# Moving the key eviction and its gain from VectorE to ScalarE in the latent-attention pair loop

A Trainium2 kernel in raw Bass, reviewed for correctness before it was run.

## The reference

~~~python
import jax, jax.numpy as jnp
from jax import lax
import numpy as np
import math
D_MODEL = 2048
BATCH = 1
SEQ = 256
DEPTH = 2
CHUNK = 64
QBLOCK = 128
N_A_LAYERS = DEPTH // 2
N_B_LAYERS = DEPTH - N_A_LAYERS
EXPAND = 2
W_A = EXPAND * D_MODEL
POOL_WINDOWS = (2, 4, 8, 16)
N_POOL_GROUPS = len(POOL_WINDOWS)
G_A = W_A // N_POOL_GROUPS
N_HEADS = 16
QK_NOPE = 128
QK_ROPE = 64
QK_HEAD = QK_NOPE + QK_ROPE
V_HEAD = 128
KV_LORA = 512
Q_LORA = 512
W_B = N_HEADS * V_HEAD
ROPE_THETA = 10000.0
EPS = 1e-6
def rmsnorm(x, g):
    x32 = x.astype(jnp.float32)
    r = x32 * lax.rsqrt(jnp.mean(x32 * x32, axis=-1, keepdims=True) + EPS)
    return (r * g.astype(jnp.float32)).astype(x.dtype)
def rope_tables(positions):
    inv = ROPE_THETA ** (-jnp.arange(0, QK_ROPE, 2, dtype=jnp.float32) / QK_ROPE)
    ang = positions.astype(jnp.float32)[..., None] * inv
    return jnp.cos(ang), jnp.sin(ang)
def apply_rope(t, cos, sin):
    c = cos[:, :, None, :].astype(t.dtype)
    s = sin[:, :, None, :].astype(t.dtype)
    t1, t2 = t[..., : QK_ROPE // 2], t[..., QK_ROPE // 2:]
    return jnp.concatenate([t1 * c - t2 * s, t2 * c + t1 * s], axis=-1)
def qk_norm_rope(t, g, cos, sin):
    t = rmsnorm(t, g)
    return jnp.concatenate([t[..., :QK_NOPE], apply_rope(t[..., QK_NOPE:], cos, sin)], axis=-1)
def causal_mean_pool(u, w):
    B, S, C = u.shape
    u32 = u.astype(jnp.float32)
    c0 = jnp.concatenate([jnp.zeros((B, 1, C), jnp.float32), jnp.cumsum(u32, axis=1)], axis=1)
    padded = jnp.pad(c0, ((0, 0), (w - 1, 0), (0, 0)))
    window_sum = c0[:, 1:] - padded[:, :S]
    count = jnp.minimum(jnp.arange(1, S + 1, dtype=jnp.float32), float(w))
    return (window_sum / count[None, :, None]).astype(u.dtype)
def pool_mixer_layer(x, norm_g, w_in, w_group, scale, w_out):
    B, S, _ = x.shape
    h = rmsnorm(x, norm_g)
    proj = h @ w_in
    u, gate = proj[..., :W_A], proj[..., W_A:]
    u = u.reshape(B, S, N_POOL_GROUPS, G_A)
    pooled = jnp.stack(
        [causal_mean_pool(u[:, :, gi], w) - u[:, :, gi] for gi, w in enumerate(POOL_WINDOWS)],
        axis=2)
    y = jnp.einsum('bsgc,gcd->bsgd', pooled, w_group).reshape(B, S, W_A) * scale
    y = y * jax.nn.silu(gate)
    return x + y @ w_out
def shared_kv(x, kv_norm_g, kv_w_a, kv_latent_g, kv_w_b, k_norm_g, cos, sin):
    B, S, _ = x.shape
    h = rmsnorm(x, kv_norm_g)
    ckv = h @ kv_w_a
    c, k_rope = ckv[..., :KV_LORA], ckv[..., KV_LORA:]
    c = rmsnorm(c, kv_latent_g)
    kv = (c @ kv_w_b).reshape(B, S, N_HEADS, QK_NOPE + V_HEAD)
    k_nope, v = kv[..., :QK_NOPE], kv[..., QK_NOPE:]
    k_rope = jnp.broadcast_to(k_rope[:, :, None, :], (B, S, N_HEADS, QK_ROPE))
    k = qk_norm_rope(jnp.concatenate([k_nope, k_rope], axis=-1), k_norm_g, cos, sin)
    return k, v
def chunk_causal_attention(q, k, v):
    S = q.shape[1]
    scale = QK_HEAD ** -0.5
    outs = []
    for i in range(S // QBLOCK):
        q0, k_end = i * QBLOCK, (i + 1) * QBLOCK
        s = jnp.einsum('bqhd,bkhd->bhqk', q[:, q0:k_end], k[:, :k_end],
                       preferred_element_type=jnp.float32) * scale
        q_chunk = (q0 + jnp.arange(QBLOCK)) // CHUNK
        k_chunk = jnp.arange(k_end) // CHUNK
        mask = k_chunk[None, :] <= q_chunk[:, None]
        s = jnp.where(mask[None, None], s, -1e30)
        p = jax.nn.softmax(s, axis=-1).astype(v.dtype)
        outs.append(jnp.einsum('bhqk,bkhd->bqhd', p, v[:, :k_end]))
    return jnp.concatenate(outs, axis=1)
def mla_layer(x, k, v, norm_g, w_in, q_latent_g, w_q_b, q_norm_g, w_out, cos, sin):
    B, S, _ = x.shape
    h = rmsnorm(x, norm_g)
    proj = h @ w_in
    q_lat, gate = proj[..., :Q_LORA], proj[..., Q_LORA:]
    q = (rmsnorm(q_lat, q_latent_g) @ w_q_b).reshape(B, S, N_HEADS, QK_HEAD)
    q = qk_norm_rope(q, q_norm_g, cos, sin)
    o = chunk_causal_attention(q, k, v).reshape(B, S, W_B)
    return x + (o * jax.nn.silu(gate)) @ w_out
def first_inputs(seed: int = 0) -> dict:
    key = jax.random.key(seed)
    ks = jax.random.split(key, 24)
    f32 = jnp.float32
    def w(k, shape, fan_in):
        return jax.random.normal(k, shape, f32) * (fan_in ** -0.5)
    def gain(k, shape):
        return 1.0 + 0.02 * jax.random.normal(k, shape, f32)
    x = jax.random.normal(ks[0], (BATCH, SEQ, D_MODEL), f32)
    offsets = jax.random.randint(ks[1], (BATCH,), 0, 64, dtype=jnp.int32) * CHUNK
    positions = (offsets[:, None] + jnp.arange(SEQ, dtype=jnp.int32)[None, :]).astype(jnp.int32)
    return {
        "x": x,
        "positions": positions,
        "a_norm_g": gain(ks[2], (N_A_LAYERS, D_MODEL)),
        "a_w_in": w(ks[3], (N_A_LAYERS, D_MODEL, 2 * W_A), D_MODEL),
        "a_w_group": w(ks[4], (N_A_LAYERS, N_POOL_GROUPS, G_A, G_A), G_A),
        "a_scale": gain(ks[5], (N_A_LAYERS, W_A)),
        "a_w_out": w(ks[6], (N_A_LAYERS, W_A, D_MODEL), W_A),
        "kv_norm_g": gain(ks[7], (D_MODEL,)),
        "kv_w_a": w(ks[8], (D_MODEL, KV_LORA + QK_ROPE), D_MODEL),
        "kv_latent_g": gain(ks[9], (KV_LORA,)),
        "kv_w_b": w(ks[10], (KV_LORA, N_HEADS * (QK_NOPE + V_HEAD)), KV_LORA),
        "k_norm_g": gain(ks[11], (QK_HEAD,)),
        "b_norm_g": gain(ks[12], (N_B_LAYERS, D_MODEL)),
        "b_w_in": w(ks[13], (N_B_LAYERS, D_MODEL, Q_LORA + W_B), D_MODEL),
        "b_q_latent_g": gain(ks[14], (N_B_LAYERS, Q_LORA)),
        "b_w_q_b": w(ks[15], (N_B_LAYERS, Q_LORA, N_HEADS * QK_HEAD), Q_LORA),
        "b_q_norm_g": gain(ks[16], (N_B_LAYERS, QK_HEAD)),
        "b_w_out": w(ks[17], (N_B_LAYERS, W_B, D_MODEL), W_B),
    }
def first_block(x, positions, a_norm_g, a_w_in, a_w_group, a_scale, a_w_out,
              kv_norm_g, kv_w_a, kv_latent_g, kv_w_b, k_norm_g,
              b_norm_g, b_w_in, b_q_latent_g, b_w_q_b, b_q_norm_g, b_w_out):
    cos, sin = rope_tables(positions)
    k = v = None
    for layer in range(DEPTH):
        if layer < N_A_LAYERS:
            x = pool_mixer_layer(x, a_norm_g[layer], a_w_in[layer], a_w_group[layer],
                                 a_scale[layer], a_w_out[layer])
        else:
            if layer == N_A_LAYERS:
                k, v = shared_kv(x, kv_norm_g, kv_w_a, kv_latent_g, kv_w_b, k_norm_g, cos, sin)
            j = layer - N_A_LAYERS
            x = mla_layer(x, k, v, b_norm_g[j], b_w_in[j], b_q_latent_g[j], b_w_q_b[j],
                          b_q_norm_g[j], b_w_out[j], cos, sin)
    return x
DEPTH_2 = 1
HEAD_DIM = 64
A_HEADS = 16
A_KV_HEADS = 2
WINDOW = 128
BLOCK = 128
B_HEADS = 16
KV_RANK = 256
IDX_HEADS = 16
IDX_DIM = 64
TOPK_MAX = 256
NUM_BUCKETS = 32
MAX_DISTANCE = 128
D_FF = 5632
CONV_WIDTH = 3
NEG_INF = -1e30
IDX_SCALE = IDX_DIM ** -0.5 * IDX_HEADS ** -0.5
MIX_WIDTH = (A_HEADS + B_HEADS) * HEAD_DIM
A_Q = A_HEADS * HEAD_DIM
A_KV = A_KV_HEADS * HEAD_DIM
B_Q = B_HEADS * HEAD_DIM
I_Q = IDX_HEADS * IDX_DIM
IN_WIDTH = A_Q + 2 * A_KV + B_Q + KV_RANK + I_Q + IDX_DIM + IDX_HEADS
SPLIT_POINTS = (
    A_Q,
    A_Q + A_KV,
    A_Q + 2 * A_KV,
    A_Q + 2 * A_KV + B_Q,
    A_Q + 2 * A_KV + B_Q + KV_RANK,
    A_Q + 2 * A_KV + B_Q + KV_RANK + I_Q,
    A_Q + 2 * A_KV + B_Q + KV_RANK + I_Q + IDX_DIM,
)
def rms_norm(x, g):
    xf = x.astype(jnp.float32)
    y = xf * lax.rsqrt(jnp.mean(xf * xf, axis=-1, keepdims=True) + EPS)
    return (y * g.astype(jnp.float32)).astype(x.dtype)
def rel_bucket(dist):
    n = jnp.maximum(dist, 0)
    max_exact = NUM_BUCKETS // 2
    nf = jnp.maximum(n, 1).astype(jnp.float32)
    large = max_exact + (jnp.log(nf / max_exact) / math.log(MAX_DISTANCE / max_exact)
                         * (NUM_BUCKETS - max_exact)).astype(jnp.int32)
    large = jnp.minimum(large, NUM_BUCKETS - 1)
    return jnp.where(n < max_exact, n, large)
def swa_attention(q, k, v, sinks, rel_table):
    Bsz, T, H, D = q.shape
    nblk = T // BLOCK
    G = H // A_KV_HEADS
    qb = q.reshape(Bsz, nblk, BLOCK, A_KV_HEADS, G, D)
    pad = ((0, 0), (BLOCK, 0), (0, 0), (0, 0))
    kp = jnp.pad(k, pad).reshape(Bsz, nblk + 1, BLOCK, A_KV_HEADS, D)
    vp = jnp.pad(v, pad).reshape(Bsz, nblk + 1, BLOCK, A_KV_HEADS, D)
    kb = jnp.concatenate([kp[:, :-1], kp[:, 1:]], axis=2)
    vb = jnp.concatenate([vp[:, :-1], vp[:, 1:]], axis=2)
    s = jnp.einsum('bnqkgd,bnskd->bnkgqs', qb, kb).astype(jnp.float32) * (D ** -0.5)
    i = jnp.arange(BLOCK, dtype=jnp.int32)[:, None]
    j = jnp.arange(2 * BLOCK, dtype=jnp.int32)[None, :]
    dist = i + BLOCK - j
    in_window = (dist >= 0) & (dist < WINDOW)
    key_pos = jnp.arange(nblk, dtype=jnp.int32)[:, None, None] * BLOCK - BLOCK + j[None]
    valid = in_window[None] & (key_pos >= 0)
    bias = jnp.transpose(rel_table[rel_bucket(dist)], (2, 0, 1))
    bias = bias.reshape(A_KV_HEADS, G, BLOCK, 2 * BLOCK).astype(jnp.float32)
    s = jnp.where(valid[None, :, None, None], s + bias[None, None], NEG_INF)
    sink = sinks.astype(jnp.float32).reshape(A_KV_HEADS, G)[None, None, :, :, None, None]
    m = jnp.maximum(jnp.max(s, axis=-1, keepdims=True), sink)
    e = jnp.exp(s - m)
    p = e / (jnp.sum(e, axis=-1, keepdims=True) + jnp.exp(sink - m))
    o = jnp.einsum('bnkgqs,bnskd->bnqkgd', p.astype(v.dtype), vb)
    return o.reshape(Bsz, T, H * D)
def dsa_attention(q, c_kv, w_uk, w_uv, q_idx, k_idx, w_idx, rel_table):
    Bsz, T, H, D = q.shape
    nblk = T // BLOCK
    topk = min(TOPK_MAX, T // 4)
    scale = D ** -0.5
    key_pos = jnp.arange(T, dtype=jnp.int32)
    def one_block(blk):
        start = blk * BLOCK
        qpos = start + jnp.arange(BLOCK, dtype=jnp.int32)
        qi = lax.dynamic_slice_in_dim(q_idx, start, BLOCK, axis=1)
        wi = lax.dynamic_slice_in_dim(w_idx, start, BLOCK, axis=1)
        qb = lax.dynamic_slice_in_dim(q, start, BLOCK, axis=1)
        dots = jnp.einsum('bqhd,bsd->bqhs', qi, k_idx).astype(jnp.float32)
        index_score = jnp.einsum('bqh,bqhs->bqs', wi.astype(jnp.float32),
                                 jax.nn.relu(dots)) * IDX_SCALE
        causal = key_pos[None, :] <= qpos[:, None]
        index_score = jnp.where(causal[None], index_score, NEG_INF)
        _, sel = lax.top_k(index_score, topk)
        c_sel = jax.vmap(lambda ck, ix: ck[ix])(c_kv, sel)
        q_lat = jnp.einsum('bqhd,hrd->bqhr', qb, w_uk)
        s = jnp.einsum('bqhr,bqkr->bqhk', q_lat, c_sel).astype(jnp.float32) * scale
        dist = qpos[None, :, None] - sel
        bias = jnp.moveaxis(rel_table[rel_bucket(dist)], -1, 2).astype(jnp.float32)
        s = jnp.where((dist >= 0)[:, :, None, :], s + bias, NEG_INF)
        p = jax.nn.softmax(s, axis=-1).astype(c_sel.dtype)
        o_lat = jnp.einsum('bqhk,bqkr->bqhr', p, c_sel)
        o = jnp.einsum('bqhr,hrd->bqhd', o_lat, w_uv)
        return o.reshape(Bsz, BLOCK, H * D)
    out = lax.map(one_block, jnp.arange(nblk, dtype=jnp.int32))
    return jnp.transpose(out, (1, 0, 2, 3)).reshape(Bsz, T, H * D)
def conv_ffn(h, w_up, conv_w, conv_b, w_down):
    u, g = jnp.split(h @ w_up, 2, axis=-1)
    u = lax.conv_general_dilated(
        u, conv_w[:, None, :], window_strides=(1,), padding=((CONV_WIDTH - 1, 0),),
        dimension_numbers=('NWC', 'WIO', 'NWC'), feature_group_count=D_FF) + conv_b
    return (jax.nn.silu(u) * g) @ w_down
def second_inputs(seed: int = 0) -> dict:
    key = jax.random.key(seed)
    ks = jax.random.split(key, 20)
    f32 = jnp.float32
    nrm = lambda k, shape, s: jax.random.normal(k, shape, f32) * s
    return {
        "x": nrm(ks[0], (BATCH, SEQ, D_MODEL), 1.0),
        "c": nrm(ks[1], (BATCH, D_MODEL), 1.0),
        "w_mod": nrm(ks[2], (DEPTH_2, D_MODEL, 6 * D_MODEL), D_MODEL ** -0.5),
        "b_mod": nrm(ks[3], (DEPTH_2, 6 * D_MODEL), 0.02),
        "norm_attn": 1.0 + nrm(ks[4], (DEPTH_2, D_MODEL), 0.02),
        "w_in": nrm(ks[5], (DEPTH_2, D_MODEL, IN_WIDTH), D_MODEL ** -0.5),
        "attn_sinks": nrm(ks[6], (DEPTH_2, A_HEADS), 0.5),
        "kv_norm": 1.0 + nrm(ks[7], (DEPTH_2, KV_RANK), 0.02),
        "w_uk": nrm(ks[8], (DEPTH_2, B_HEADS, KV_RANK, HEAD_DIM), KV_RANK ** -0.5),
        "w_uv": nrm(ks[9], (DEPTH_2, B_HEADS, KV_RANK, HEAD_DIM), KV_RANK ** -0.5),
        "rel_bias": nrm(ks[10], (NUM_BUCKETS, A_HEADS + B_HEADS), 0.3),
        "w_out": nrm(ks[11], (DEPTH_2, MIX_WIDTH, D_MODEL), MIX_WIDTH ** -0.5),
        "norm_ffn": 1.0 + nrm(ks[12], (DEPTH_2, D_MODEL), 0.02),
        "w_up": nrm(ks[13], (DEPTH_2, D_MODEL, 2 * D_FF), D_MODEL ** -0.5),
        "conv_w": nrm(ks[14], (DEPTH_2, CONV_WIDTH, D_FF), CONV_WIDTH ** -0.5),
        "conv_b": nrm(ks[15], (DEPTH_2, D_FF), 0.02),
        "w_down": nrm(ks[16], (DEPTH_2, D_FF, D_MODEL), D_FF ** -0.5),
        "norm_final": 1.0 + nrm(ks[17], (D_MODEL,), 0.02),
    }
def second_block(x, c, w_mod, b_mod, norm_attn, w_in, attn_sinks, kv_norm, w_uk, w_uv,
              rel_bias, w_out, norm_ffn, w_up, conv_w, conv_b, w_down, norm_final):
    Bsz, T, _ = x.shape
    rel_a = rel_bias[:, :A_HEADS]
    rel_b = rel_bias[:, A_HEADS:]
    c_act = jax.nn.silu(c)
    for l in range(DEPTH_2):
        mod = c_act @ w_mod[l] + b_mod[l]
        sh1, sc1, g1, sh2, sc2, g2 = [m[:, None, :] for m in jnp.split(mod, 6, axis=-1)]
        h = rms_norm(x, norm_attn[l]) * (1.0 + sc1) + sh1
        qa, ka, va, qb, ckv, qi, ki, wi = jnp.split(h @ w_in[l], SPLIT_POINTS, axis=-1)
        qa = qa.reshape(Bsz, T, A_HEADS, HEAD_DIM)
        ka = ka.reshape(Bsz, T, A_KV_HEADS, HEAD_DIM)
        va = va.reshape(Bsz, T, A_KV_HEADS, HEAD_DIM)
        qb = qb.reshape(Bsz, T, B_HEADS, HEAD_DIM)
        ckv = rms_norm(ckv, kv_norm[l])
        qi = qi.reshape(Bsz, T, IDX_HEADS, IDX_DIM)
        out_a = swa_attention(qa, ka, va, attn_sinks[l], rel_a)
        out_b = dsa_attention(qb, ckv, w_uk[l], w_uv[l], qi, ki, wi, rel_b)
        mix = jnp.concatenate([out_a, out_b], axis=-1) @ w_out[l]
        x = x + g1 * mix
        h = rms_norm(x, norm_ffn[l]) * (1.0 + sc2) + sh2
        x = x + g2 * conv_ffn(h, w_up[l], conv_w[l], conv_b[l], w_down[l])
    return rms_norm(x, norm_final)
def setup_inputs(seed=0):
    out = dict(first_inputs(seed))
    for name, value in second_inputs(seed + 1).items():
        if name != "x":
            out[name + "_2"] = value
    return out
def reference(
    x, positions, a_norm_g, a_w_in, a_w_group, a_scale, a_w_out, kv_norm_g, kv_w_a, kv_latent_g,
    kv_w_b, k_norm_g, b_norm_g, b_w_in, b_q_latent_g, b_w_q_b, b_q_norm_g, b_w_out, c_2,
    w_mod_2, b_mod_2, norm_attn_2, w_in_2, attn_sinks_2, kv_norm_2, w_uk_2, w_uv_2, rel_bias_2,
    w_out_2, norm_ffn_2, w_up_2, conv_w_2, conv_b_2, w_down_2, norm_final_2,
):
    x = first_block(
        x, positions, a_norm_g, a_w_in, a_w_group, a_scale, a_w_out, kv_norm_g, kv_w_a,
        kv_latent_g, kv_w_b, k_norm_g, b_norm_g, b_w_in, b_q_latent_g, b_w_q_b, b_q_norm_g,
        b_w_out,
    )
    return second_block(
        x, c_2, w_mod_2, b_mod_2, norm_attn_2, w_in_2, attn_sinks_2, kv_norm_2, w_uk_2, w_uv_2,
        rel_bias_2, w_out_2, norm_ffn_2, w_up_2, conv_w_2, conv_b_2, w_down_2, norm_final_2,
    )
_drawn_inputs = setup_inputs
def setup_inputs(seed=0):
    import zlib
    import numpy as np
    out = dict(_drawn_inputs(seed))
    spreads = {}
    factors = {'a_norm_g': 3.294,
     'a_scale': 4.562,
     'kv_norm_g': 8.0,
     'kv_latent_g': 8.0,
     'k_norm_g': 8.0,
     'b_norm_g': 8.0,
     'b_q_latent_g': 8.0,
     'b_q_norm_g': 8.0,
     'norm_attn_2': 17.196,
     'attn_sinks_2': 64.0,
     'kv_norm_2': 64.0,
     'norm_ffn_2': 33.792,
     'conv_b_2': 62.104,
     'norm_final_2': 7.812,
     'b_mod_2': 3.54,
     'rel_bias_2': 8.0}
    for name, (base, spread) in spreads.items():
        noise = np.random.default_rng([zlib.crc32(name.encode()), seed]).standard_normal(out[name].shape)
        drawn = base * np.exp(spread * noise) if base else spread * noise
        out[name] = __import__('jax').numpy.asarray(drawn.astype(out[name].dtype))
    for name, factor in factors.items():
        out[name] = (out[name] * factor).astype(out[name].dtype)
    return out
~~~

## The kernel before

This version passed the check below.

Parts that the change does not touch are left out, as marked.

~~~python
from contextlib import ExitStack
import numpy as np
import concourse.bass as bass
from concourse import mybir
F32 = mybir.dt.float32
F32R = mybir.dt.float32r
I32 = mybir.dt.int32
ALU = mybir.AluOpType
ACT = mybir.ActivationFunctionType
AX = mybir.AxisListType
P = 128
TOK = 256
HALVES = TOK // P
D = 2048
KD = D // P
EPS = 1e-6
NEG = -1e30
POOL_WINDOWS = (2, 4, 8, 16)
GROUPS = len(POOL_WINDOWS)
W_A = 2 * D
G_A = W_A // GROUPS
PAD = max(POOL_WINDOWS)
HEADS = 16
NOPE, ROPE, VD, LORA = 128, 64, 128, 512
QK = NOPE + ROPE
CHUNK = 64
PAIRS = HEADS // 2
HD = 64
TILES = HEADS * HD // P
RANK = 256
TOPK = 64
WINDOW = 128
BUCKETS = 32
WINDOW_ROW, CAUSAL_ROW = 32, 64
DFF = 5632
KF = DFF // P
FBLOCKS = DFF // 512
IDX_SCALE = HD ** -0.5 * HEADS ** -0.5
COL_QA, COL_KA, COL_VA, COL_QB, COL_C, COL_QI, COL_KW = 0, 1024, 1152, 1280, 2304, 2560, 3584
KW = HD + HEADS
T_KA, T_VA, T_QB, T_C, T_QI = COL_KA // P, COL_VA // P, COL_QB // P, COL_C // P, COL_QI // P
PROJ = COL_KW // P
N_VEC0, N_VEC1 = 11, 6
RING = 4
AHEAD = 3
SLAB_K = 2
SLAB_N = 512
SLAB = SLAB_K * SLAB_N
SC = P + TOK
V_A_NORM, V_A_SCALE, V_KV_NORM, V_KV_LAT, V_B_NORM, V_Q_LAT = 0, 16, 48, 64, 68, 84
V_NORM_ATTN, V_C, V_KV_NORM2, V_KN, V_QN, V_KR, V_QR, V_KRS, V_QRS = 88, 104, 120, 122, 123, 124, 125, 126, 127
V_BMOD, V_NORM_FFN, V_NORM_FIN, V_CONV, V_CONVB = 128, 224, 240, 256, 256 + 3 * KF
V_ROWS = V_CONVB + KF
TWO_PI_A = 6.28125
TWO_PI_B = float(np.float32(np.round((2 * np.pi - TWO_PI_A) * 2 ** 21) / 2 ** 21))
TWO_PI_C = float(2 * np.pi - TWO_PI_A - TWO_PI_B)
ROUND = 1.5 * 2 ** 23
PI_CLAMP = 3.1415925
def constants():
# ... lines 60 to 68 left out
    parts["rcount"] = np.tile(np.concatenate([1 / np.minimum(t + 1, w) for w in POOL_WINDOWS])[None], (P, 1))
    parts["rwindow"] = np.tile(np.array([1 / w for w in POOL_WINDOWS])[None], (P, 1))
    parts["inv_freq"] = np.tile(np.float32(10000.0) ** (-np.arange(0, ROPE, 2, dtype=np.float32) / np.float32(ROPE)), 4)[:, None]
# ... lines 72 to 90 left out
SB_END = 229344
LOW, MOD_AT, W_AT, MID, H_AT, FAR = 16512, 73824, 82048, 114880, 148288, 181056
TMP_AT = LOW + 4 * KD * TOK + 4 * RING * SLAB + 64
MOD_RING, MOD_TILES = 3, 2 * KD
MOD_RAW_AT = SB_END - MOD_RING * 4096
GROUP_AT = [0] + [40 + 56 * g for g in range(GROUPS)]
GATE_AT = [16, 72, 128, 168]
GATED_AT = [40, 96, 152, 192]
KV_AT, GATES_AT, PAIRS_AT, OUT_AT, IN2_AT = 224, 241, 245, 305, 337
MIX_AT = IN2_AT + 64
FF_AT = MIX_AT + 32
LINES_AT, BIAS_STORE_AT, BIAS_LOAD_AT, BIAS_TURN_AT = 250, 257, 327, IN2_AT + 47
ATT_SCORES = ([17 + 3 * p for p in range(TILES)], [64 + 2 * p for p in range(TILES)])
ATT_TURN, ATT_OUT, ATT_EXP = 3, 4, (0, 1)
ATT_END = 84
DUP_AT, IDX_PREP_AT, LAT_AT, LAT_SPREAD_AT, TOP_AT = 10, 42, 34, 40, 54
IDX_TILES = {43: 0, 44: 1, 45: 6, 46: 7, 49: 2, 50: 3, 51: 4, 53: 5}
WIN_ADDED = {69: 0, 73: 1, 77: 2, 81: 3}
LATE_MODS, LATE_MODS_AT = 5 * MOD_TILES, IN2_AT + 92
MOD_SUM_BLOCK = 3
MOD_PACE = ((16, 0), (62, 32), (74, 32), (122, 64), (134, 64), (188, 96), (202, 96), (214, 104), (241, 104), (285, 128),
# ... lines 112 to 123 left out
class Count:
# ... lines 125 to 128 left out
    def value(self, add=0):
        return self.k + add
    def total(self):
        return self.k
    def slot(self, ring):
# ... lines 134 to 136 left out
def two_block_kernel(nc, t, out, cols):
    fixed = ExitStack()
    with fixed:
# ... lines 140 to 147 left out
        def sem(name):
            return fixed.enter_context(nc.semaphore(name))
# ... lines 150 to 185 left out
        acc = [fixed.enter_context(nc.psum_tensor(f"acc{s}", [P, 4, TOK], F32)) for s in range(2)]
        sums = fixed.enter_context(nc.psum_tensor("sums", [P, 2, 512], F32))
        side = fixed.enter_context(nc.psum_tensor("side", [P, 2, 512], F32))
# ... lines 189 to 192 left out
        line_rows = nc.dram_tensor("line_rows", [2 * HEADS, SC], F32)
        bias_lines = nc.dram_tensor("bias_lines", [2 * HEADS, P, SC], F32)
# ... lines 195 to 499 left out
        def _(act):
            slabs, done, macros, groups, lats = (Count() for _ in range(5))
            def split(n):
                for _ in range(n):
# ... lines 504 to 512 left out
                    slabs.step()
            def product(n):
                done.step(n)
                act.wait_ge(slab_used, done.value(RING))
                s = macros.slot(2)
                return s
            def taken(ins):
                ins.then_inc(acc_taken[macros.slot(2)], 1)
                macros.step()
            vec_src = [
                (0, V_A_NORM, 16, t["a_norm_g"][0]), (0, V_A_SCALE, 32, t["a_scale"][0]), (0, V_KV_NORM, 16, t["kv_norm_g"]),
                (0, V_KV_LAT, 4, t["kv_latent_g"]), (0, V_B_NORM, 16, t["b_norm_g"][0]), (0, V_Q_LAT, 4, t["b_q_latent_g"][0]),
                (0, V_NORM_ATTN, 16, t["norm_attn_2"][0]), (0, V_C, 16, t["c_2"][0]), (0, V_KV_NORM2, 2, t["kv_norm_2"][0]),
                (0, V_KN, 1, t["k_norm_g"][0:NOPE]), (0, V_QN, 1, t["b_q_norm_g"][0, 0:NOPE])]
            for r, at, n, v in vec_src:
                act.dma_start(rows[r][at:at + n, :], v.rearrange("(r c) -> r c", c=P)).then_inc(vec0_in, 16)
# ... lines 529 to 533 left out
            def square_added(m):
                by = macros.total() - 4 + m
                act.wait_ge(acc_taken[by % 2], by // 2 + 2)
                if m >= 2:
                    act.wait_ge(sq_added, sq_adds.value(m - 1))
                square(m, tmp[min(m, 1)])
            lasts = Count()
            def square_last():
# ... lines 542 to 544 left out
                act.activation(tmp[1][:, 0:2, :], xT[:, 12:14, :], ACT.Square).then_inc(half_squared, 1)
                by = macros.total() - 1
                act.wait_ge(acc_taken[by % 2], by // 2 + 2)
                act.activation(tmp[1][:, 2:4, :], xT[:, 14:16, :], ACT.Square).then_inc(sq_ready, 1)
            def root():
                groups.step()
                act.wait_ge(sq_summed, groups.value())
                act.activation(x_ms[:, :], rms_cols, ACT.Sqrt, bias=eps[:, :], scale=1.0 / D).then_inc(std_ready, 1)
            norms = Count()
            firsts = Count()
            def h_part(j, shift=None, hi=h_hi, by_tile=False):
# ... lines 556 to 563 left out
                if shift is None and by_tile:
                    act.activation(hi[:, 0, :], x[:, 0, :], ACT.Copy)
                    act.wait_ge(norm_ready, norms.value())
                    last = act.activation(hi[:, 1, :], x[:, 1, :], ACT.Copy)
                elif shift is None:
                    last = act.activation(hi[:, 2 * j:2 * j + 2, :], x, ACT.Copy)
                else:
                    for n in range(2):
# ... lines 572 to 588 left out
            act.wait_ge(x_meaned, 1)
            act.activation(x_ms[:, :], x_ms[:, :], ACT.Sqrt, bias=eps[:, :], scale=1.0 / D).then_inc(std_ready, 1)
            split(2)
            for j in range(KD // 2):
# ... lines 593 to 595 left out
            act.wait_ge(vec_ready, 1)
            act.activation(silu_c[:, :], vec[:, V_C:V_C + KD], ACT.Silu).then_inc(csilu_ready, 1)
            pools = Count()
            def split_to(n):
                split(n - slabs.total())
            def pooled_hi(q):
                pools.step()
                act.wait_ge(pool_ready, pools.value())
                act.activation(pool_hi[:, 4 * q:4 * q + 4, :], tmp[q][:, :, :], ACT.Copy).then_inc(pool_hi_ready, 1)
            def gate_silu(q):
                s = product(8)
                taken(act.activation(gate_a[:, 4 * q:4 * q + 4, :], acc[s][:, :, :], ACT.Silu))
            def y_split(g, q):
                done.step(4)
                act.wait_ge(acc_taken[macros.slot(2)], macros.turn(2, 2))
                macros.step()
                hi = y_two[g == 2][0]
                act.activation(hi[:, 4 * q:4 * q + 4, :], tmp[q][:, :, :], ACT.Copy).then_inc(y_hi_ready, 1)
            for g in range(GROUPS):
                at = GROUP_AT[g]
# ... lines 616 to 650 left out
            def after_taken():
                act.wait_ge(acc_taken[macros.slot(2)], macros.turn(2, 2))
                macros.step()
            def latent(a, b):
                after_taken()
                act.activation(b[:, :, :], a[:, :, :], ACT.Square).then_inc(lat_sq, 1)
                lats.step()
            def latent_split(a, hi, k):
                act.wait_ge(lat_stat, lats.value())
                act.activation(rms_std[:, :], lat_sum, ACT.Sqrt, bias=eps[:, :], scale=1.0 / (k * P)).then_inc(lat_std, 1)
                act.wait_ge(lat_norm, lats.value())
                act.activation(hi[:, :, :], a[:, 0:k, :], ACT.Copy).then_inc(lat_hi_ready, 1)
            def swap_halves(o, x):
                for n in range(2):
                    to, x0 = n * ROPE, x[n]
                    act.activation(o[to:to + 32, :], x0[32:64, :], ACT.Copy)
                    last = act.activation(o[to + 32:to + 64, :], x0[0:32, :], ACT.Copy)
                return last
            split_to(KV_AT + 7)
            for j in range(KD // 2):
                h_part(j)
                if j < 5:
                    split(1)
            sq_adds.step(3)
            root()
            split(1)
            done.step(8 + 1 + 8)
            latent(kq[0], kq[1])
            after_taken()
            act.activation(kr_sq[:, :], kr_raw[0:ROPE, :], ACT.Square)
            act.activation(kr_raw[ROPE:P, :], kr_raw[0:ROPE, :], ACT.Copy)
            swap_halves(kr_swap, (kr_raw, kr_raw)).then_inc(kr_ready, 1)
            split(2)
            latent_split(kq[0], c_hi, 4)
            split(6)
            act.wait_ge(lat_lo_ready, 1)
            latent(kq[0], kq[1])
            done.step(4)
            macros.step()
            split_to(PAIRS_AT + 2)
            latent_split(kq[0], q_hi, 4)
            split_to(PAIRS_AT + 4)
            pairs = Count()
            def m_stage_k(slot):
                s = product(2)
                macros.step()
                act.wait_ge(m_pv, pairs.value(1))
                act.activation(vs[slot][:, :, :], acc[s][:, 2:4, :], ACT.Copy)
                act.activation(tmp[0][:, 0:2, :], acc[s][:, 0:2, :], ACT.Square).then_inc(m_ksq, 1)
            def m_stage_q():
                s = product(2)
                macros.step()
                act.activation(tmp[0][:, 2:4, :], acc[s][:, 0:2, :], ACT.Square)
                act.activation(qr_sq[:, :], acc[s][:, 2, :], ACT.Square).then_inc(m_sq, 1)
                return s
            def m_swap(s):
                act.wait_ge(m_qk, pairs.value(1))
                swap_halves(qr_swap, (acc[s][0:ROPE, 2, :], acc[s][ROPE:P, 2, :])).then_inc(m_swapped, 1)
                pairs.step()
            def m_roots():
                act.wait_ge(m_stat, pairs.value())
                act.activation(m_root[:, :], m_squares, ACT.Sqrt, bias=eps[:, :], scale=1.0 / QK).then_inc(m_std, 1)
            heads = Count()
            def m_turn_in():
                act.wait_ge(m_turned, heads.value())
                act.activation(m_probT[:, :, :], sums[:, :, 0:SC], ACT.Copy).then_inc(m_turned_in, 1)
            def m_spread_in():
                act.wait_ge(m_spread, pairs.value())
                act.activation(m_kinv[:, :], sums[:, 1, :], ACT.Copy, scale=QK ** -0.5).then_inc(m_kinv_ready, 1)
            def m_silu(p):
                act.wait_ge(gate_in, p + 2)
                act.activation(gate_b[:, 2 * p:2 * p + 4, :], gate_b[:, 2 * p:2 * p + 4, :], ACT.Silu).then_inc(gate_ready, 1)
            def m_hi(p, n=1):
                act.wait_ge(m_out_ready, p + n)
                c = slice(2 * p, 2 * (p + n))
                act.activation(h_hi[:, c, :], gate_b[:, c, :], ACT.Copy).then_inc(m_mix_hi, 1)
            def m_exps():
                act.wait_ge(m_max_ready, heads.value(1))
                for half, (lo, hi) in enumerate(((0, P), (P, SC))):
                    for a in range(2):
                        last = act.activation(m_prob[:, a, lo:hi], m_prob[:, a, lo:hi], ACT.Exp, bias=m_neg[:, half, a:a + 1],
                                              accum_out=m_sum[:, half, a:a + 1])
                last.then_inc(m_exp, 1)
                heads.step()
            for n in range(PAIRS):
                at, last = pair_at(n), n == PAIRS - 1
                if n:
                    m_spread_in()
                if n % 2:
                    m_silu(n - 1)
                if last:
                    m_hi(0, 2)
                split_to(at + 5)
                m_stage_k(n % 2)
                split_to(at + 6)
# ... lines 746 to 782 left out
            for j in range(KD // 2):
                h_part(j, 0, by_tile=True)
                if j >= 3:
                    split(1)
            base = macros.total()
            def evict(n_slabs, *parts):
                done.step(n_slabs)
                act.wait_ge(slab_used, done.value(RING))
                a = acc[macros.slot(2)]
                for o, x in parts:
                    last = act.activation(o, x(a), ACT.Copy)
                taken(last)
            first_sets = Count()
            def kv_evict(n, o, x):
                if n == 0:
                    first_sets.step()
                    done.step(1)
                    act.wait_ge(kv_made, first_sets.value())
                    taken(act.activation(o, x(acc[macros.slot(2)]), ACT.Copy))
                else:
                    evict(1, (o, x))
            def group(t0, n=4):
                return proj[:, t0:t0 + n, :], lambda a: a[:, 0:n, :]
            def product_out(s):
# ... lines 807 to 812 left out
                if s == 32:
                    evict(8, group(T_C))
                    by = macros.total() - 1
                    act.wait_ge(acc_taken[by % 2], by // 2 + 2)
                    act.activation(c_sq[:, :, :], proj[:, T_C:T_C + 2, :], ACT.Square).then_inc(lat_sq, 1)
                    lats.step()
# ... lines 819 to 832 left out
            def turned_in(kind, p):
                sm = att[kind]
                act.wait_ge(sm["turned"], p + 1)
                if p >= 2:
                    act.wait_ge(sm["pv"], p - 1)
                act.activation(probT[p % 2][:, :, :], sums[:, :, 0:SC], ACT.Copy).then_inc(sm["turned_in"], 1)
            def mix_high(kind, p):
                act.wait_ge(att[kind]["pv"], p + 1)
                act.activation(halved((mixw_hi, h_hi)[kind][:, p, :]), out_cols, ACT.Copy).then_inc(att[kind]["mix_hi"], 1)
            def exps(kind, p):
                sm, a = att[kind], p % AHEAD
# ... lines 844 to 851 left out
            def scaled_rows(kind, p):
                sm, a = att[kind], p % AHEAD
                act.wait_ge(sm["inv"], p + 1)
                for half, (lo, hi) in enumerate(((0, P), (P, SC))):
                    for e in range(2):
                        last = act.activation(prob[a][:, e, lo:hi], prob[a][:, e, lo:hi], ACT.Copy, scale=a_inv[a][:, half, e:e + 1])
                last.then_inc(sm["prob"], 1)
            relus = Count()
            def index_relu():
                n = relus.total()
                relus.step()
                act.wait_ge(idx_dots, n + 1)
# ... lines 864 to 866 left out
            for s in range(ATT_END):
# ... lines 868 to 881 left out
                if s == LAT_AT:
                    act.wait_ge(lat_stat, lats.value())
                    act.activation(x_ms[:, :], side[:, 0, SC:SC + HALVES], ACT.Sqrt, bias=eps[:, :], scale=1.0 / RANK).then_inc(lat_std, 1)
                if s == LAT_SPREAD_AT + 2:
                    act.wait_ge(lat_norm, lats.value())
                    act.activation(lat_hi[:, :, :], c_norm[:, :, :], ACT.Copy).then_inc(lat_hi_ready, 1)
                product_out(s)
                split_to(IN2_AT + s + 4)
# ... lines 890 to 904 left out
            def ff_u():
                act.wait_ge(acc_taken[macros.slot(2)], macros.turn(2, 2))
                macros.step()
                act.activation(conv_silu[:, :, :], conv[:, :, :], ACT.Silu).then_inc(conv_silu_ready, 1)
            def ff_g(a):
                act.wait_ge(acc_taken[macros.slot(2)], macros.turn(2, 2))
                macros.step()
                act.activation(f_hi[a][:, :, :], f_raw[:, :, :], ACT.Copy).then_inc(f_hi_ready, 1)
            for i in range(FBLOCKS):
                split_to(ff_at(i) + 15)
# ... lines 915 to 930 left out
            act.wait_ge(fin_turned, 1)
            act.activation(y_tok[0][:, :, :], side[:, :, :], ACT.Copy).then_inc(y_copied, 1)
            square_last()
            act.wait_ge(fin_turned, 2)
            act.activation(y_tok[1][:, :, :], side[:, :, :], ACT.Copy).then_inc(y_copied, 1)
            groups.step()
            act.wait_ge(sq_summed, groups.value())
            act.activation(x_ms[:, :], sums[:, 0, 0:HALVES], ACT.Sqrt, bias=eps[:, :], scale=1.0 / D).then_inc(std_ready, 1)
            act.wait_ge(fin_turned, 3)
            act.wait_ge(fin_inv, 1)
# ... lines 941 to 943 left out
            act.wait_ge(fin_turned, 4)
            act.activation(y_tok[3][:, 0, :], acc_banks[(macros.total() + 1) % 2][:, 0, :], ACT.Copy, scale=x_inv[:, 0:1]).then_inc(y_scaled[3], 1)
        @block.vector
        def _(dve):
# ... lines 948 to 972 left out
            def split(n):
                for _ in range(n):
# ... lines 975 to 983 left out
                    mod_tiles()
            def product(n):
                done.step(n)
                dve.wait_ge(slab_used, done.value(RING))
                return macros.slot(2)
            def taken(ins):
                ins.then_inc(acc_taken[macros.slot(2)], 1)
                macros.step()
            def col(c, n=1, rows=P):
                return vec[0:rows, c:c + n]
            link(dve.memset(ones[:, :], 1.0))
# ... lines 995 to 1054 left out
            dve.wait_ge(vec_turned, 1)
            dve.tensor_copy(vec[:, 0:P], side[:, 0, 0:P]).then_inc(vec_ready, 1)
            norms.step()
            dve.wait_ge(vec_ready, 1)
# ... lines 1059 to 1062 left out
            for j in range(KD // 2):
# ... lines 1064 to 1069 left out
                if j == 5:
                    dve.wait_ge(vec_turned, 2)
                    dve.tensor_copy(vec[:, P:V_ROWS], side[:, 1, 0:V_ROWS - P]).then_inc(vec_ready, 1)
            dve.wait_ge(vec_ready, 2)
            link(dve.memset(csum[:, :, 0:PAD], 0.0))
            def add_product(n_slabs, m, scale=None):
                s = product(n_slabs)
                if scale is None:
                    taken(dve.tensor_tensor(xT[:, bass.ds(m, 4), :], acc[s][:, :, :], xT[:, bass.ds(m, 4), :], ALU.add))
                else:
# ... lines 1080 to 1082 left out
                    taken(last)
            def add_last(n_slabs, scale=None):
                s = product(n_slabs)
                for half in range(2):
# ... lines 1087 to 1097 left out
            def take_mod(v):
                mods.step()
                dve.wait_ge(mod_summed, mods.value())
                m = flat(mod[:, bass.ds(v, 1), :])
                dve.tensor_tensor(m, mod_cols, vec[:, bass.ds(v * KD + V_BMOD, KD)], ALU.add).then_inc(mod_ready, 1)
            dve.wait_ge(table_in, 16)
            dve.wait_ge(csilu_ready, 1)
# ... lines 1105 to 1107 left out
            def pool(g, q):
# ... lines 1109 to 1117 left out
                dve.scalar_tensor_tensor(tmp[q][:, :, :], tmp[q][:, :, :], tab("rwindow", g, g + 1),
                                         acc[s][:, :, :], ALU.mult, ALU.subtract).then_inc(acc_taken[s], 1)
                dve.wait_ge(acc_taken[s], macros.turn(2, 2))
                macros.step()
                dve.tensor_copy(tmp[q][:, :, 0:PAD], first16[:, :, :]).then_inc(pool_ready, 1)
# ... lines 1123 to 1127 left out
            def gate(g, q):
                s = product(4)
                for n in range(4):
                    last = dve.scalar_tensor_tensor(tmp[q][:, n, :], acc[s][:, n, :], col(V_A_SCALE + 8 * g + 4 * q + n),
                                                    gate_a[:, 4 * q + n, :], ALU.mult, ALU.mult)
                taken(last)
            def y_low(g, q):
                ys.step()
# ... lines 1136 to 1157 left out
            def gated(g):
                at = GATED_AT[g]
                split_to(at)
                for _ in range(2):
                    done.step(8)
                    dve.wait_ge(acc_taken[macros.slot(2)], macros.turn(2, 2))
                    macros.step()
                gate(g, 0)
# ... lines 1166 to 1195 left out
            def added():
                by = macros.total() - 1
                dve.wait_ge(acc_taken[by % 2], by // 2 + 2)
            scaled, low = norm_parts(8, lambda c: col(V_KV_NORM + c), inv=None, hi=hk_hi, lo=hk_lo)
            dve.wait_ge(y_lo_ready, ys.value())
            for m in range(4):
# ... lines 1202 to 1209 left out
                low(2 * m + 1)
            scaled, low = norm_parts(16, lambda c: col(V_B_NORM + c), inv=None)
            scaled(0)
            scaled(1)
# ... lines 1214 to 1224 left out
            def latent(a, k, gain, hi, lo, src=None, inv=lat_inv):
# ... lines 1226 to 1228 left out
                for n in range(k):
                    last = dve.scalar_tensor_tensor(a[:, n, :], (src or (lambda n: a[:, n, :]))(n), col(gain + n),
                                                    inv[:, :], ALU.mult, ALU.mult)
                last.then_inc(lat_norm, 1)
                dve.wait_ge(lat_hi_ready, lats.value())
                dve.tensor_tensor(lo[:, :, :], a[:, 0:k, :], f32(hi[:, :, :]), ALU.subtract).then_inc(lat_lo_ready, 1)
            s = product(8)
            taken(dve.tensor_tensor(kq[0][:, :, :], acc[s][:, :, :], inv4, ALU.mult))
            split(1)
            s = product(1)
            taken(dve.tensor_tensor(kr_raw[0:ROPE, :], acc[s][0:ROPE, 0, :], rms_inv[0:ROPE, :], ALU.mult))
            split(2)
            latent(kq[0], 4, V_KV_LAT, c_hi, c_lo)
            split(6)
            dve.wait_ge(lat_lo_ready, 1)
            s = product(8)
            taken(dve.tensor_tensor(kq[0][:, :, :], acc[s][:, :, :], inv4, ALU.mult))
            def rope_keys():
                dve.wait_ge(trig_ready, 1)
                link(dve.tensor_scalar(sin[:, :], sin[:, :], tab("rope_sign"), None, ALU.mult))
                dve.wait_ge(kr_ready, 1)
                dve.scalar_tensor_tensor(kr_rot[:, :], kr_raw[:, :], col(V_KR), cos[:, :], ALU.mult, ALU.mult)
                link(dve.scalar_tensor_tensor(kr_swap[:, :], kr_swap[:, :], col(V_KRS), sin[:, :], ALU.mult, ALU.mult))
                dve.tensor_tensor(kr_rot[:, :], kr_rot[:, :], kr_swap[:, :], ALU.add).then_inc(kr_done, 1)
            dve.wait_ge(line_sum, 1)
            dve.tensor_copy(lines[:, :], side[0:2 * HEADS, 1, 0:SC]).then_inc(line_ready, 1)
            split_to(PAIRS_AT + 2)
            latent(kq[0], 4, V_Q_LAT, q_hi, q_lo)
            def take_gates(p):
                s = product(4)
                taken(dve.tensor_tensor(gate_b[:, 2 * p:2 * p + 2, :], acc[s][:, 0:2, :],
                                        rms_inv[:, :].unsqueeze(1).broadcast_to([P, 2, TOK]), ALU.mult))
                dve.wait_ge(acc_taken[(macros.total() - 1) % 2], (macros.total() - 1) // 2 + 2)
                dve.sem_inc(gate_in, 1)
            take_gates(0)
            split_to(PAIRS_AT + 4)
            dve.scalar_tensor_tensor(gain1[:, :], mod[:, 1, :], 1.0, col(V_NORM_ATTN, KD), ALU.add, ALU.mult)
            pairs, heads = Count(), Count()
            def m_take_q(slot):
                pairs.step()
                dve.wait_ge(m_sq, pairs.value())
                for e in range(2):
                    r = slice(e * ROPE, (e + 1) * ROPE)
                    last = dve.tensor_tensor(tmp[0][r, 2 + e, :], tmp[0][r, 2 + e, :], qr_sq[r, :], ALU.add)
                last.then_inc(m_q_folded, 1)
                dve.wait_ge(m_swapped, pairs.value())
                s = product(2)
                dve.tensor_scalar(kq[slot][:, 2:4, :], acc[s][:, 0:2, :], col(V_QN), None, ALU.mult)
                taken(dve.scalar_tensor_tensor(qr[slot][:, :], acc[s][:, 2, :], col(V_QR), cos[:, :], ALU.mult, ALU.mult))
                link(dve.scalar_tensor_tensor(qr_swap[:, :], qr_swap[:, :], col(V_QRS), sin[:, :], ALU.mult, ALU.mult))
                dve.tensor_tensor(qr[slot][:, :], qr[slot][:, :], qr_swap[:, :], ALU.add).then_inc(m_qk, 1)
            def m_take_k(slot):
                dve.wait_ge(m_ksq, pairs.value(1))
                s = product(2)
                taken(dve.tensor_scalar(kq[slot][:, 0:2, :], acc[s][:, 0:2, :], col(V_KN), None, ALU.mult))
                sq = tmp[0][0:ROPE, 0:2, :]
                dve.tensor_tensor(sq, sq, kr_sq[:, :].unsqueeze(1).broadcast_to([ROPE, 2, TOK]), ALU.add).then_inc(m_folded, 1)
            def m_reciprocals():
                dve.wait_ge(m_std, pairs.value())
                dve.reciprocal(m_rinv[:, :], m_root[:, :]).then_inc(m_recip, 1)
            def row_max(mx, pr):
                dve.tensor_reduce(mx[:, 0, :], pr[:, :, 0:P], AX.X, ALU.max)
                link(dve.tensor_reduce(mx[:, 1, :], pr[:, :, P:SC], AX.X, ALU.max))
            def scale_rows(pr, inv):
                dve.tensor_tensor(pr[:, :, 0:P], pr[:, :, 0:P], inv[:, 0, :].unsqueeze(2).broadcast_to([P, 2, P]), ALU.mult)
                return dve.tensor_tensor(pr[:, :, P:SC], pr[:, :, P:SC], inv[:, 1, :].unsqueeze(2).broadcast_to([P, 2, TOK]), ALU.mult)
            def m_soft():
                heads.step()
                dve.wait_ge(m_score, heads.value())
                dve.wait_ge(m_kinv_ready, heads.value())
                for e in range(2):
                    for half, (lo, n) in enumerate(((0, P), (P, TOK))):
                        last = dve.scalar_tensor_tensor(m_prob[:, e, lo:lo + n], side[:, e, lo:lo + n], m_rinv[:, 4 + 2 * e + half:5 + 2 * e + half],
                                                        m_kinv[:, e * TOK:e * TOK + n], ALU.mult, ALU.mult)
                link(last)
                dve.memset(m_prob[0:CHUNK, :, P - CHUNK:P], NEG)
                link(dve.memset(m_prob[0:CHUNK, :, SC - CHUNK:SC], NEG))
                row_max(m_max, m_prob)
                dve.tensor_scalar(m_neg[:, :, :], m_max[:, :, :], -1.0, None, ALU.mult).then_inc(m_max_ready, 1)
            def m_scale():
                dve.wait_ge(m_exp, heads.value())
                link(dve.reciprocal(m_inv[:, :, :], m_sum[:, :, :]))
                scale_rows(m_prob, m_inv).then_inc(m_prob_ready, 1)
            def m_gate(p):
                dve.wait_ge(m_pv, p + 3)
                dve.wait_ge(gate_ready, p // 2 + 1)
                g = flat(gate_b[:, 2 * p:2 * p + 2, :])
                dve.tensor_tensor(g, sums[:, 0, :], g, ALU.mult).then_inc(m_out_ready, 1)
            lows = Count()
            def m_low(p, n=1):
                lows.step()
                dve.wait_ge(m_mix_hi, lows.value())
                c = slice(2 * p, 2 * (p + n))
                dve.tensor_tensor(h_lo[:, c, :], gate_b[:, c, :], f32(h_hi[:, c, :]), ALU.subtract).then_inc(mix_lo, 1)
            for n in range(PAIRS):
                at, last = pair_at(n), n == PAIRS - 1
                if n:
                    m_soft()
                    m_take_k(n % 2)
                if last:
                    m_low(0, 2)
                split_to(at + 5)
                if n == 0:
                    m_take_k(0)
                    rope_keys()
                split_to(at + 7)
                if n:
                    m_scale()
                if last:
                    m_low(2, 2)
                m_take_q(n % 2)
                if last:
                    m_low(4, 2)
                split_to(at + 10)
                m_reciprocals()
                if n:
                    m_gate(n - 1)
                if not last:
                    split_to(at + 12)
                    take_gates(n + 1)
                if n == 5:
                    take_mod(3)
            split_to(OUT_AT + 7)
            m_low(PAIRS - 2)
            split_to(OUT_AT + 8)
            m_soft()
            split_to(OUT_AT + 10)
            m_scale()
            split_to(OUT_AT + 14)
            m_gate(PAIRS - 1)
            m_low(PAIRS - 1)
            for m in range(3):
                split_to(OUT_AT + (18, 19, 28)[m])
                add_product((15, 1, 8)[m], 4 * m)
                if m in (1, 2):
                    split(2)
                    add_squares(m)
            split_to(OUT_AT + 35)
            add_last(8)
            squares.step(4)
            norm_root()
            norm(24, lambda c: gain1[:, c:c + 1], shift=0)
            take_mod(4)
            dve.wait_ge(mod_ready, 6)
            dve.scalar_tensor_tensor(gain2[:, :], mod[:, 4, :], 1.0, col(V_NORM_FFN, KD), ALU.add, ALU.mult)
            dve.wait_ge(sinks_in, 16)
            def softmax(kind, p):
                sm, a = att[kind], p % AHEAD
                if p == 0:
# ... lines 1378 to 1412 left out
            def index_add(p):
                n = adds.total()
                adds.step()
                dve.wait_ge(idx_relu, n + 1)
# ... lines 1417 to 1452 left out
            for s in range(ATT_END):
# ... lines 1454 to 1466 left out
                if s == LAT_SPREAD_AT:
                    dve.wait_ge(lat_spread, 1)
                    for n in range(2):
                        last = dve.scalar_tensor_tensor(halved(c_norm[:, n, :]), halved(proj[:, T_C + n, :]), col(V_KV_NORM2 + n), lat_cols, ALU.mult, ALU.mult)
                    last.then_inc(lat_norm, 1)
                if s == IDX_PREP_AT:
# ... lines 1473 to 1484 left out
                if s in WIN_ADDED:
                    add_product(4, 4 * WIN_ADDED[s], scale=2)
                split_to(IN2_AT + s + 4)
                for kind in range(2):
# ... lines 1489 to 1498 left out
            for m in range(3):
                split_to(MIX_AT + 16 + 8 + 4 * m)
                add_product(4, 4 * m, scale=2)
                if m in (1, 2):
                    split(2)
# ... lines 1504 to 1531 left out
            for i in range(FBLOCKS):
# ... lines 1533 to 1546 left out
                elif i == 2:
                    for m in range(4):
                        split_to(ff_at(i) + 22 + 2 * m)
                        a = product(2)
                        by = first_down + m
                        dve.wait_ge(acc_taken[by % 2], by // 2 + 2)
                        o = ff_sum[:, 4 * m:4 * m + 4, :]
                        taken(dve.tensor_tensor(o, acc[a][:, :, :], o, ALU.add))
# ... lines 1555 to 1585 left out
            dve.wait_ge(fin_turned, 4)
            dve.tensor_scalar(y_tok[3][:, 1, :], acc_banks[(macros.total() + 1) % 2][:, 1, :], x_inv[:, 1:2], None, ALU.mult).then_inc(y_scaled[3], 1)
        @block.tensor
        def _(pe):
# ... lines 1590 to 1601 left out
            def set_free():
                s = macros.slot(2)
                pe.wait_ge(acc_taken[s], macros.turn(2, 1))
                macros.step()
                return s
# ... lines 1607 to 1805 left out
            def m_key_sums():
                pairs.step()
                pe.wait_ge(m_folded, pairs.value())
                head_sums(0, True)
            def m_sums():
                pe.wait_ge(m_q_folded, pairs.value())
                head_sums(2, False).then_inc(m_stat, 1)
            def turn(o, pr):
# ... lines 1814 to 1831 left out
            def m_scores(slot):
                pe.wait_ge(m_qk, pairs.value(1))
                pe.wait_ge(kr_done, 1)
                pe.wait_ge(m_std, pairs.value())
                for half, (lo, n) in enumerate(((0, P), (P, TOK))):
                    tok = slice(half * P, (half + 1) * P)
                    for e in range(2):
                        mm(side[:, e, lo:lo + n], kq[slot][:, 2 + e, tok], kq[slot][:, e, 0:n], start=half == 0)
                    for e in range(2):
                        r = slice(e * ROPE, (e + 1) * ROPE)
                        last = mm(side[:, e, lo:lo + n], qr[slot][r, tok], kr_rot[r, 0:n], stop=half == 1)
                last.then_inc(m_score, 1)
            def m_spreads():
                pe.wait_ge(m_recip, pairs.value())
                for n in range(4):
                    last = spread_column(sums[:, 1, n * P:(n + 1) * P], m_rinv[:, n:n + 1])
# ... lines 1848 to 1897 left out
            def evicted(n):
                pe.wait_ge(acc_taken[(base + n) % 2], (base + n) // 2 + 2)
            def tile_scores(q, k):
                for lo, n in ((0, P), (P, TOK)):
# ... lines 1902 to 1959 left out
            def index_dots(p):
                evicted(3 if p < 2 else 4 if p >= 6 else 5)
                pe.wait_ge(side_taken, 2)
                if dots.total():
                    pe.wait_ge(idx_relu, dots.total())
                dots.step()
                tile_scores(proj[:, T_QI + p, :], ki_dup).then_inc(idx_dots, 1)
# ... lines 1967 to 2105 left out
INPUTS = ("x", "positions", "a_norm_g", "a_w_in", "a_w_group", "a_scale", "a_w_out", "kv_norm_g", "kv_w_a", "kv_latent_g",
# ... lines 2107 to 2109 left out
def kernel(**inputs):
# ... lines 2111 to 2116 left out
    dram = {name: nc.dram_tensor(f"in_{name}", a.shape, mybir.dt.from_np(a.dtype), kind="ExternalInput").ap()
            for name, a in arrays.items()}
    out = nc.dram_tensor("out_0", (1, TOK, D), F32, kind="ExternalOutput").ap()
# ... lines 2120 to 2123 left out
~~~

## The change

In the pair loop of the first block's attention, ScalarE already reads the key product for the value copy and the squares. The change lets it also write the gained keys into `kq[slot][:, 0:2, :]` with a scaled Copy and release the accumulator, so VectorE no longer reads that PSUM tile. VectorE keeps only the fold of the rope squares, which moves after its slab splits on every trip. A wait on `m_score` protects the two-slot key buffer against the score matmuls of two pairs earlier.

~~~diff
--- before.py
+++ after.py
@@ -694,10 +694,12 @@
             def m_stage_k(slot):
                 s = product(2)
                 macros.step()
                 act.wait_ge(m_pv, pairs.value(1))
+                act.wait_ge(m_score, pairs.value(-1) if pairs.total() > 1 else 0)
                 act.activation(vs[slot][:, :, :], acc[s][:, 2:4, :], ACT.Copy)
                 act.activation(tmp[0][:, 0:2, :], acc[s][:, 0:2, :], ACT.Square).then_inc(m_ksq, 1)
+                act.activation(kq[slot][:, 0:2, :], acc[s][:, 0:2, :], ACT.Copy, scale=vec[:, V_KN:V_KN + 1]).then_inc(acc_taken[s], 1)
             def m_stage_q():
                 s = product(2)
                 macros.step()
                 act.activation(tmp[0][:, 2:4, :], acc[s][:, 0:2, :], ACT.Square)
@@ -1278,10 +1280,10 @@
                 link(dve.scalar_tensor_tensor(qr_swap[:, :], qr_swap[:, :], col(V_QRS), sin[:, :], ALU.mult, ALU.mult))
                 dve.tensor_tensor(qr[slot][:, :], qr[slot][:, :], qr_swap[:, :], ALU.add).then_inc(m_qk, 1)
             def m_take_k(slot):
                 dve.wait_ge(m_ksq, pairs.value(1))
-                s = product(2)
-                taken(dve.tensor_scalar(kq[slot][:, 0:2, :], acc[s][:, 0:2, :], col(V_KN), None, ALU.mult))
+                product(2)
+                macros.step()
                 sq = tmp[0][0:ROPE, 0:2, :]
                 dve.tensor_tensor(sq, sq, kr_sq[:, :].unsqueeze(1).broadcast_to([ROPE, 2, TOK]), ALU.add).then_inc(m_folded, 1)
             def m_reciprocals():
                 dve.wait_ge(m_std, pairs.value())
@@ -1323,14 +1325,13 @@
             for n in range(PAIRS):
                 at, last = pair_at(n), n == PAIRS - 1
                 if n:
                     m_soft()
-                    m_take_k(n % 2)
                 if last:
                     m_low(0, 2)
                 split_to(at + 5)
+                m_take_k(n % 2)
                 if n == 0:
-                    m_take_k(0)
                     rope_keys()
                 split_to(at + 7)
                 if n:
                     m_scale()
~~~

## The check

The check is the build for the chip, then a run in the instruction-level simulator with its race detector on. The run must end, and the outputs must be finite and agree with the reference within bounds. The ways it can end:

A. it passes
B. a data race: two accesses to the same memory (SBUF, PSUM or DRAM) that nothing orders, a PSUM bank conflict among them
C. a semaphore race: a wait that different increments can meet, or an increment or clear that is not ordered with a wait and can change what the wait sees
D. deadlock or hang: instructions wait on each other for ever, whether the build finds the cycle, the simulator stops, or the run times out
E. NaN or inf turns up in an output or on the way
F. wrong values: finite, but they differ from the reference by more than the check allows
G. a read of memory that was never written or still holds another tile's data, or an access out of bounds
H. the build refuses the kernel: no space, an operand or instruction that the hardware rules do not allow, or a check of the builder such as low-precision accumulation
I. the chip stops the program with an error

## The review, before the run

**Semaphore bases.** `m_gate(p)` waits `m_pv >= p + 3`, so `m_pv` starts at 2. `m_soft` waits `m_score >= 1` for pair 0, so `m_score` starts at 0. ScalarE steps `pairs` in `m_swap`, so it holds n when `m_stage_k` runs for pair n.

**Key slot reuse, n >= 2.** The new wait is `m_score >= n - 1`, which means the scores of pairs 0..n-2 are done. That is exactly the last reader of `kq[n % 2]`. The existing wait `m_pv >= n + 1` covers pair n-2 as well. Safe.

**Key slot, n = 1.** `kq[1]` last held the query-latent squares, read by TensorE. ScalarE waited for `lat_stat` in `latent_split`. Safe.

**Key slot, n = 0.** The new wait is 0 and orders nothing. `kq[0]` last held the query latent. VectorE's last read of it is in `latent(kq[0], 4, V_Q_LAT, q_hi, q_lo)`: after `lat_hi_ready`, it runs `dve.tensor_tensor(lo[:, :, :], a[:, 0:k, :], ...)` and increments `lat_lo_ready` to 2. That read covers tiles 0:4, and ScalarE now overwrites tiles 0:2. Formerly VectorE did both.

The ordering has to come from what ScalarE waits for after its `q_hi` copy.
- `split_to(PAIRS_AT + 4)` and `split_to(at + 5)` split slabs 247, 248 and 249. They need slabs 243, 244 and 245 used.
- `product(2)` needs slab 246 used.
- `m_pv >= 1` is met by the priming.
- No visible ScalarE line waits for `lat_lo_ready >= 2`.

The TensorE side could still supply the order.
- Slabs 245 and 246 are the pair-0 key product over `c_hi` and `c_lo`. That product needs only `lat_lo_ready >= 1`.
- VectorE split both slabs at `split_to(PAIRS_AT + 2)`, before it entered `latent`.
- With macros in the order query latent, gates 0, keys 0, `set_free` for keys 0 waits for the query-latent eviction. That eviction also precedes the subtraction.
- Raw slab 249 reuses the slot of 245, which VectorE had already read.

Splitting exactly to `PAIRS_AT + 2` looks meant to let keys 0 run during the query normalisation. Only a hidden wait, such as a TensorE wait for `lat_lo_ready >= 2` before keys 0, would close the gap. In real time the three splits probably leave margin, so values would likely be right, but a detector that follows ordering would report the pair.

**Keys to scores.** ScalarE's key write precedes its `m_sq` increment. VectorE waits for `m_sq` before `m_qk`, and TensorE waits for `m_qk`. Safe.

**Accumulator.** The releasing instruction is ScalarE's last read of `acc[s]`, so `acc_taken[s]` is not early. There is one increment per key macro as before, and VectorE still steps `macros`. The earlier macro on that slot was taken before TensorE wrote this one, so increments stay ordered. VectorE no longer touches this bank.

**Fold.** VectorE still waits for `m_ksq`. `m_folded` still follows `m_soft`, so anything TensorE infers about `side` from it holds.

**Deadlock.** VectorE now splits to `at + 5` before `m_take_k`. ScalarE already splits that far before `m_stage_k`, and trip 0 already used this order. `m_low(0, 2)` needs `m_hi(0, 2)`, which ScalarE issues before `m_stage_k`. No cycle found.

**Operands and numerics.** `V_KN` is 123, inside the first `vec` half, and ScalarE waited `vec_ready >= 1`. Copy with a per-partition `scale` is used elsewhere. The arithmetic is the same fp32 product.

The place that deserves the least trust is the first trip's write into `kq[0]`, against VectorE's subtraction that makes `q_lo`.

A 38%, B 51%, C 2%, D 3%, E 1%, F 2%, G 1%, H 2%, I 0%

Forecast: B

## The result

The version failed with a data race.

~~~text
RaceCondition: Single-core race (core 0)
WRITE(kq0_108) without proper synchronization with prior op READ(kq0_108) which is DVE instruction #612, but this WRITE is only synchronized with DVE instructions through #611.
Prior Instruction I-6292 : DVE TensorTensor wait:S[lat_hi_ready]>=2 out=[dt.float32r@q_lo_136_set:[[1024, 128], [1, 1024]]] in=[dt.float32@kq0_108_set:[[1024, 128], [1, 1024]], dt.float32@q_hi_135_set:[[1024, 128], [1, 1024]]] op=AluOpType.subtract  update:S[lat_lo_ready]++1
Current Instruction I-3005 : ACT Activation out=[dt.float32@kq0_108_set:[[1024, 128], [1, 512]]] in=[dt.float32@acc0_set:[[1024, 128], [1, 512]], 0, dt.float32@vec_58_set+122:[[432, 128], [1, 1]], 0] func=ActivationFunctionType.Copy  update:S[acc_taken0]++1
~~~

## The repair

A later version passed the same check. Against the failing version:

~~~diff
--- before.py
+++ after.py
@@ -689,19 +689,22 @@
             macros.step()
             split_to(PAIRS_AT + 2)
             latent_split(kq[0], q_hi, 4)
             split_to(PAIRS_AT + 4)
             pairs = Count()
             def m_stage_k(slot):
                 s = product(2)
                 macros.step()
                 act.wait_ge(m_pv, pairs.value(1))
-                act.wait_ge(m_score, pairs.value(-1) if pairs.total() > 1 else 0)
+                if pairs.total() > 1:
+                    act.wait_ge(m_score, pairs.value(-1))
+                else:
+                    act.wait_ge(lat_lo_ready, 2)
                 act.activation(vs[slot][:, :, :], acc[s][:, 2:4, :], ACT.Copy)
                 act.activation(tmp[0][:, 0:2, :], acc[s][:, 0:2, :], ACT.Square).then_inc(m_ksq, 1)
                 act.activation(kq[slot][:, 0:2, :], acc[s][:, 0:2, :], ACT.Copy, scale=vec[:, V_KN:V_KN + 1]).then_inc(acc_taken[s], 1)
             def m_stage_q():
                 s = product(2)
                 macros.step()
                 act.activation(tmp[0][:, 2:4, :], acc[s][:, 0:2, :], ACT.Square)
                 act.activation(qr_sq[:, :], acc[s][:, 2, :], ACT.Square).then_inc(m_sq, 1)
                 return s
~~~

## Why

The fault is a write-after-read on `kq[0]` that lost its order when the write moved from VectorE to ScalarE.

**The two accesses.** The reader is in VectorE's `latent(kq[0], 4, V_Q_LAT, q_hi, q_lo)`. Its last line is `dve.tensor_tensor(lo[:, :, :], a[:, 0:k, :], f32(hi[:, :, :]), ALU.subtract).then_inc(lat_lo_ready, 1)`. It reads all 1024 columns of `kq[0]` and waits for `lat_hi_ready` at 2. The tool prints it as DVE #612, with output `q_lo_136_set`.

The writer is the new ScalarE line `act.activation(kq[slot][:, 0:2, :], acc[s][:, 0:2, :], ACT.Copy, scale=vec[:, V_KN:V_KN + 1])`. It writes the first 512 of those columns. Before the change VectorE did this write in `m_take_k(0)`, later in its own program than the subtraction, and that version passed.

**Which trip.** `kq[0]` is the slot of trips 0, 2, 4 and 6. From trip 2 on, the new wait asks `m_score` for at least 1. The scores of pair 0 wait for `m_qk`, which VectorE increments in `m_take_q`, after the subtraction. So those trips are ordered past #612, and only trip 0 can give this message.

**What trip 0 waits for.** `pairs.total()` is 0, so `act.wait_ge(m_score, pairs.value(-1) if pairs.total() > 1 else 0)` waits for 0 and orders nothing. `m_pv >= 1` is met by the initial value, since `m_gate(p)` expects `p + 3`. `product(2)` waits for `slab_used`.

The latest ScalarE wait on VectorE's query-latent work in the printed lines is `act.wait_ge(lat_norm, lats.value())` in `latent_split`. VectorE increments `lat_norm` on the scaling instruction just before the subtraction. That fits "only synchronized with DVE instructions through #611", though the message does not say what #611 is. It does show that no path through TensorE carried the order either.

**The repair.** In the `else` branch, `act.wait_ge(lat_lo_ready, 2)` is the line that cures it. `lat_lo_ready` is 1 after the KV latent and 2 after the query latent. The second increment is attached to the racing subtraction itself, so once the wait passes the read is over. This is real ordering, not a way to quiet the checker, and the repaired version passed.

It adds no cycle. ScalarE already waits for `lat_norm`, and between that increment and the subtraction VectorE waits only for `lat_hi_ready` at 2. ScalarE issues that increment in `latent_split(kq[0], q_hi, 4)`, which stands before `m_stage_k(0)` in its code.

Trip 1 also takes the `else` branch, where the wait is already met. The `if` branch keeps the former `m_score` wait for trips 2 to 7. That wait concerns a different hazard, the score matmuls of two pairs earlier, and is not what cures this failure. The moved call `m_take_k(n % 2)` and the fold are unchanged by the repair.

**Not settled.** The evidence does not show how much time separated the two accesses, or whether any value actually came out wrong.

## On a chip

It could do harm on a chip: the architecture page of the Trainium skill says engines run in parallel and that unsynchronised access to the same memory is a real hazard. If ScalarE's write came first, the first two of the four tiles of `q_lo` would be key values minus `q_hi`, and the queries would be wrong. ScalarE splits slabs between its `q_hi` copy and this write, so the bad order may be rare, but no wait rules it out; no chip run is shown.

## The review in hindsight

The forecast was right, and it named the exact pair of accesses. The deciding step was evaluating the new guard on the first trip: "The new wait is 0 and orders nothing." The review then asked who had last read `kq[0]` before the loop, rather than only which pair had. It listed ScalarE's remaining waits and found none on `lat_lo_ready` at 2.

It also followed the possible indirect order through the slabs and the accumulator. It concluded that only an unprinted wait, such as one on TensorE, could close the gap; the tool's "only synchronized with DVE instructions through #611" settles that.

One real slip: "`V_KN` is 123" is wrong. The constant list gives `V_KN` 122 and `V_QN` 123, and the tool message shows `vec_58_set+122`. The conclusion drawn there, that the column lies in the first half of `vec`, still holds.

## What to carry to other kernels

When a write moves to another engine, any earlier access of that buffer by the old engine can lose its order before the write, including accesses before the loop. A guard built from "the user two trips ago" is empty on the first trips, so find what the buffer held before the loop and check that each of its readers there is ordered before the write. Check that the wait is on an increment attached to the last reader itself, or to something ordered after it; one from the instruction before it, such as `lat_norm` here, does not cover that read.
